# A change to a kernel

A Trainium2 kernel in Tile. Each change is traced through the code before it is run; then its result is given, and at the end why.

## The inputs

From the reference program:

~~~python
D_MODEL = 1024
BATCH = 1
SEQ = 512
DEPTH = 2
HEAD_DIM = 64
HA = 8
DIL_PATTERNS = ((128, 1), (512, 4), (2048, 16))
HB = 4
C_CONV = 512
CONV_K = 31
D_FF = 2816
N_BUCKETS = 32
REL_MAX_DIST = 2048
BLK = 128
MIX_W = 512
A_W = HA * HEAD_DIM
B_W = HB * 2 * HEAD_DIM
IN_W = 3 * A_W + 3 * B_W + 2 * C_CONV
N_BRANCH = 3
EPS = 1e-6
NEG = -1e30
kernel_name = "hybrid_gated_dilated_diff_conformer_block"
_drawn_inputs = setup_inputs
def setup_inputs(seed: int = 0) -> dict:
    key = jax.random.key(seed)
    ks = jax.random.split(key, 20)
    def nrm(k, shape, scale):
        return jax.random.normal(k, shape, jnp.float32) * scale
    D = D_MODEL
    return {
        "x": nrm(ks[0], (BATCH, SEQ, D), 1.0),
        "c": nrm(ks[1], (BATCH, D), 1.0),
        "rel_bias": nrm(ks[2], (N_BUCKETS, HA + HB), 0.2),
        "w_ada": nrm(ks[3], (DEPTH, D, 9 * D), 0.5 * D ** -0.5),
        "b_ada": nrm(ks[4], (DEPTH, 9 * D), 0.02),
        "norm_g": 1.0 + nrm(ks[5], (DEPTH, 3, D), 0.02),
        "w_ffn_in": nrm(ks[6], (DEPTH, 2, D, 2 * D_FF), D ** -0.5),
        "w_ffn_out": nrm(ks[7], (DEPTH, 2, D_FF, D), D_FF ** -0.5),
        "w_in": nrm(ks[8], (DEPTH, D, IN_W), D ** -0.5),
        "qk_gain": 1.0 + nrm(ks[9], (DEPTH, 6, HEAD_DIM), 0.02),
        "lambda_vec": nrm(ks[10], (DEPTH, 4, HEAD_DIM), 0.1),
        "subln_g": 1.0 + nrm(ks[11], (DEPTH, 2 * HEAD_DIM), 0.02),
        "conv_w": nrm(ks[12], (DEPTH, CONV_K, C_CONV), CONV_K ** -0.5),
        "conv_b": nrm(ks[13], (DEPTH, C_CONV), 0.02),
        "conv_ln_g": 1.0 + nrm(ks[14], (DEPTH, C_CONV), 0.02),
        "conv_ln_b": nrm(ks[15], (DEPTH, C_CONV), 0.02),
        "w_branch": nrm(ks[16], (DEPTH, N_BRANCH, MIX_W, D), MIX_W ** -0.5),
        "w_gate": nrm(ks[17], (DEPTH, D, N_BRANCH * D), D ** -0.5),
        "b_gate": nrm(ks[18], (DEPTH, N_BRANCH * D), 0.02),
        "w_out": nrm(ks[19], (DEPTH, D, D), D ** -0.5),
    }
def setup_inputs(seed=0):
    import zlib
    import numpy as np
    out = dict(_drawn_inputs(seed))
    spreads = {}
    factors = {'rel_bias': 3.77,
     'norm_g': 7.26,
     'qk_gain': 8.0,
     'lambda_vec': 8.0,
     'subln_g': 35.401,
     'conv_b': 22.649,
     'conv_ln_g': 42.166,
     'conv_ln_b': 42.043,
     'b_gate': 8.0}
    for name, (base, spread) in spreads.items():
        noise = np.random.default_rng([zlib.crc32(name.encode()), seed]).standard_normal(out[name].shape)
        drawn = base * np.exp(spread * noise) if base else spread * noise
        out[name] = __import__('jax').numpy.asarray(drawn.astype(out[name].dtype))
    for name, factor in factors.items():
        out[name] = (out[name] * factor).astype(out[name].dtype)
    return out
~~~

## The kernel

This version passes the check below. Parts that the changes do not touch are left out, as marked.

~~~python
import math
from collections import deque
from contextlib import ExitStack
import numpy as np
import concourse.bacc as _bacc
import concourse.bass as bass
import concourse.tile as tile
from concourse import mybir
from concourse.bass_utils import run_bass_kernel_spmd
from concourse.masks import make_identity
F32 = mybir.dt.float32
F32R = mybir.dt.float32r
I32 = mybir.dt.int32
AF = mybir.ActivationFunctionType
ALU = mybir.AluOpType
AX = mybir.AxisListType
P = 128
T = 512
D = 1024
KD = 8
L = 2
FT = 22
GROUPS = ((0, 8), (8, 16), (16, 22))
ORDER = (1, 2, 6, 7, 5, 3, 4)
HA = 8
HB = 4
NH = HA + HB
TAPS = 31
EPS = 1e-6
NEG = -1e30
HALF = (slice(0, 256), slice(256, 512))
FULL = slice(0, 512)
PO_BADA = 0
PO_NORM = 72
PO_BGATE = 96
PO_CONVW = 120
PO_CONVB = 244
PO_LNG = 248
PO_LNB = 252
PO_QA = 256
PO_KA = 257
PO_QB = 258
PO_KB = 259
PO_SUB = 260
NPAR = 261
PITCH = 768
AHEAD = 2
def t5_bucket(dist):
    d = np.maximum(dist.astype(np.float32), np.float32(1.0))
    large = 16 + (np.log(d / np.float32(16)) / np.float32(math.log(2048 / 16))
                  * np.float32(16)).astype(np.int32)
    return np.where(dist < 16, dist, np.minimum(large, 31))
def distance_tables():
    d = 511 - np.arange(640)
    oh = np.zeros((32, 640), np.float32)
    ok = d >= 0
    oh[t5_bucket(np.maximum(d, 0))[ok], np.nonzero(ok)[0]] = 1.0
    count = np.where(ok, (d <= 128).astype(int) + (d % 4 == 0) + (d % 16 == 0), 0)
    add = np.zeros((NH, 640), np.float32)
    add[:HA] = np.where(count > 0, np.log(np.maximum(count, 1)), NEG).astype(np.float32)
    add[HA:] = np.where(ok, 0.0, NEG).astype(np.float32)
    return oh, add
class Trunk:
    def __init__(self, tc, ctx, io, stop):
# ... lines 65 to 67 left out
        E = ctx.enter_context
        self.cp = E(tc.tile_pool(name="const", bufs=1))
        self.wp = E(tc.tile_pool(name="weights", bufs=1))
        self.ap_ = E(tc.tile_pool(name="acts", bufs=1))
        self.pp = E(tc.tile_pool(name="psum", bufs=1, space=bass.MemoryType.PSUM))
        self.uid = 0
        self.spare = None
        self.ready = False
        self.zspare = None
        self.pairs = {}
        self.keys = self.plan(stop)
        self.quarters = {}
        self.loaded = deque()
    def name(self, s):
        self.uid += 1
        return f"{s}_{self.uid}"
    def t2k(self, s="t"):
        return self.ap_.tile([P, T], F32, tag="t2k", name=self.name(s), bufs=5)
    def t4k(self, shape, dt, s="t"):
        return self.ap_.tile(shape, dt, tag="t4k", name=self.name(s), bufs=10)
    def small(self, n, s="sm", dt=F32):
        return self.ap_.tile([P, n], dt, tag=f"small{n}", name=self.name(s), bufs=5)
    def act_tiles(self, s):
        return (self.ap_.tile([P, 2, T], F32R, tag="ah", name=self.name(s + "h"), bufs=5),
                self.ap_.tile([P, 2, T], F32R, tag="al", name=self.name(s + "l"), bufs=5))
    def act_pair(self, s):
        if self.spare is None:
            h, lo = self.act_tiles(s)
            self.spare = (h[:, 1, :], lo[:, 1, :])
            return h[:, 0, :], lo[:, 0, :]
        got, self.spare = self.spare, None
        return got
    def z4k(self, s):
        t = self.ap_.tile([P, 2 * (T + TAPS - 1)], F32, tag="z", name=self.name(s), bufs=4)
        return t[:, 0:D]
    def bank(self, tag):
        return self.pp.tile([P, T], F32, tag=tag, name=self.name(tag),
                            bufs={"mm": 4, "s": 3, "o": 1}[tag])
    def plan(self, stop):
        n = 0
        for l in range(L):
            for s in range(3):
                n += 1
                if s == 1:
                    for j in range(4):
                        yield from (("u", l, 4 + j), ("u", l, j))
                    for i in range(8):
                        yield from (("qkv", l, i, sub) for sub in range(4))
                    for br in range(3):
                        for d in range(KD):
                            if d % 2 == 0:
                                yield ("branch", l, br, d // 2)
                            yield ("gate", l, br * 8 + d)
                    yield from (("out", l, d) for d in range(KD))
                else:
                    yield from self.ffn_plan(n, l, s // 2)
                if n == stop:
                    return
    def ffn_blocks(self, n):
        plain = 4 if n == 1 else 2
        out = [("plain", m) for m in range(3 if n == 1 else 0, plain)]
        pend = None
        for j in range(plain // 2, FT // 2):
            out.append(("pair", j))
            if pend is not None:
                out.append(("down", pend))
            pend = {GROUPS[0][1]: 0, GROUPS[1][1]: 1}.get(2 * j + 2)
        return out
    def ffn_plan(self, n, l, f):
        if n == 1:
            yield from (("first", k) for k in range(KD))
        blocks = self.ffn_blocks(n)
        early = False
        for (kind, i), nxt in zip(blocks, blocks[1:] + [("end", 0)]):
            if kind == "plain":
                yield ("in", l, f, i, 0)
                yield ("in", l, f, i, 1)
            elif kind == "down":
                yield from (("down", l, f, i, d) for d in range(KD))
            else:
                for p in ORDER:
                    if p == 1 and early:
                        continue
                    if p == 3 and nxt[0] == "pair":
                        yield ("up", l, f, nxt[1], 1)
                    yield ("up", l, f, i, p)
                early = nxt[0] == "pair"
        yield from (("down", l, f, 2, d) for d in range(KD))
    def source(self, key):
        io, kind = self.io, key[0]
        if kind == "first":
            k = key[1]
            return (io["w_plain"][0, 0, 0:3, :, :, k * P:(k + 1) * P]
                    .rearrange("m g p c -> p (m g) c"), 768)
        if kind == "in":
            return io["w_plain"][key[1], key[2], key[3], key[4]], 1024
        if kind == "down":
            g = key[3]
            return io[f"w_down{g}"][key[1], key[2], key[4]], (GROUPS[g][1] - GROUPS[g][0]) * P
        if kind == "qkv":
            return io["w_qkv"][key[1], key[2], :, key[3] * 768:(key[3] + 1) * 768], 768
        if kind == "branch":
            return io["w_branch"][key[1], key[2], key[3]], 1024
        return io["w_" + kind][key[1], key[2]], 1024
    def load(self):
        key = next(self.keys, None)
        if key is None:
            return
        kind = key[0]
        if kind == "up":
            raw, n = self.block(*key[1:]), 1024
        else:
            src, n = self.source(key)
            raw = self.raw()
            r = raw[:, :n]
            if len(src.shape) == 3:
                r = r.rearrange("p (a b) -> p a b", b=src.shape[2])
            self.nc.sync.dma_start(r, src)
        self.loaded.append((key, *self.halves(key, raw, n)))
    def raw(self):
        return self.wp.tile([P, 1024], F32, tag="wraw", name=self.name("wr"), bufs=5)
    def halves(self, key, raw, n):
        nc = self.nc
        kind = key[0]
        hi = self.wp.tile([P, 1024], F32R, tag="whi", name=self.name("wh"), bufs=3)
        lo = self.wp.tile([P, 1024], F32R, tag="wlo", name=self.name("wl"), bufs=3)
        nc.scalar.activation(hi[:, :n], raw[:, :n], AF.Copy)
        second = (kind == "u" and key[2] == 0) or (kind == "in" and key[3:] == (0, 1))
        eng = nc.gpsimd if kind == "first" or second else nc.vector
        eng.tensor_tensor(lo[:, :n], raw[:, :n], hi[:, :n].bitcast(F32), op=ALU.subtract)
        return hi, lo
    def block(self, l, f, j, p):
        sub = self.nc.vector.tensor_tensor
        if p == 1:
            self.pairs[j] = {}
            for q in (11, 21, 12, 22):
# ... lines 204 to 207 left out
        if p == 6:
# ... lines 209 to 211 left out
            sub(b["t2"], b[22], b["t1"], op=ALU.subtract)
        elif p == 7:
            sub(b[12], b[22], b[12], op=ALU.subtract)
        elif p == 4:
            sub(b[21], b[21], b["t2"], op=ALU.subtract)
        return b[{1: 11, 2: 21, 6: "t2", 7: 12, 5: "t1", 3: 22, 4: 21}[p]]
    def weight(self, *key):
        while len(self.loaded) < AHEAD:
            before = len(self.loaded)
            self.load()
            if len(self.loaded) == before:
                break
        got, hi, lo = self.loaded.popleft()
        assert got == key, (got, key)
        return hi, lo
    def split(self, dst, src):
        hi, lo = dst
        self.nc.scalar.activation(hi, src, AF.Copy)
        self.nc.vector.tensor_tensor(lo, src, hi.bitcast(F32), op=ALU.subtract)
    def mm_steps(self, ps, w, wcol, a, start, stop, rng=FULL):
        nc = self.nc
        ah, al = a
        nc.tensor.matmul(ps[:, rng], w[0][:, wcol], ah[:, rng], start=start, stop=False)
        yield
        nc.tensor.matmul(ps[:, rng], w[1][:, wcol], ah[:, rng], start=False, stop=False)
        yield
        nc.tensor.matmul(ps[:, rng], w[0][:, wcol], al[:, rng], start=False, stop=stop)
        yield
    def mm(self, *args):
        for _ in self.mm_steps(*args):
            pass
    def mmk(self, ps, w, acts, ks, first, last, rng=FULL, base=0):
        for k in ks:
            self.mm(ps, w, slice((k - base) * P, (k - base + 1) * P), acts[k],
                    k == first, k == last, rng)
    def rsqrt(self, v, n):
        nc = self.nc
        y = self.small(n, "rs")
        nh = self.small(n, "nh")
        t = self.small(n, "rt")
        nc.vector.tensor_scalar(y.bitcast(I32), v.bitcast(I32), 1, None, op0=ALU.logical_shift_right)
        nc.vector.tensor_scalar(y.bitcast(I32), y.bitcast(I32), -1.0, float(0x5F3759DF),
                                op0=ALU.mult, op1=ALU.add)
        nc.vector.tensor_scalar(nh, v, -0.5, None, op0=ALU.mult)
        if n <= 2:
            for _ in range(3):
# ... lines 258 to 271 left out
    def token_sum(self, tiles, toks, scale, eps):
        nc = self.nc
        po = self.bank("s")
        n = len(toks)
        for c, t in enumerate(toks):
            for j, a in enumerate(tiles):
                nc.tensor.matmul(po[:, c:c + 1], a[:, t * P:(t + 1) * P], self.ones[:, 0:1],
                                 start=j == 0, stop=j == len(tiles) - 1)
        v = self.small(n, "ts")
        nc.vector.tensor_scalar(v, po[:, 0:n], scale, eps, op0=ALU.mult, op1=ALU.add)
        return v
    def token_bcast(self, col, toks):
        pb = self.bank("s")
        for c, t in enumerate(toks):
            self.nc.tensor.matmul(pb[:, t * P:(t + 1) * P], col[:, c:c + 1].to_broadcast([P, P]),
                                  self.ident, start=True, stop=True)
        return pb
    def setup(self):
        nc, io, cp = self.nc, self.io, self.cp
        self.par = cp.tile([P, L, NPAR], F32, name="par")
        row = self.t4k([P, D], F32, "crow")
        nc.scalar.dma_start(row[0:1, :], io["c"])
        nc.scalar.dma_start(self.par[:, 0, :], io["par"][:, 0, :])
        xt = cp.tile([P, KD, T], F32, name="x")
# ... lines 296 to 298 left out
        self.h = [(cp.tile([P, T], F32R, name=f"hh{k}"), cp.tile([P, T], F32R, name=f"hl{k}"))
                  for k in range(KD)]
        self.acc = cp.tile([P, T], F32, name="ssq")
        self.sq7 = cp.tile([P, T], F32, name="sq7")
        self.ident = cp.tile([P, P], F32, name="ident")
        make_identity(nc, self.ident)
        self.ones = cp.tile([P, 2], F32, name="ones")
        nc.vector.memset(self.ones, 1.0)
        self.mod = [cp.tile([P, 72], F32, name=f"mod{l}") for l in range(L)]
        self.shift = [cp.tile([P, 24], F32, name=f"shift{l}") for l in range(L)]
        self.amp = [cp.tile([P, 24], F32, name=f"amp{l}") for l in range(L)]
        self.res = [cp.tile([P, 24], F32, name=f"res{l}") for l in range(L)]
        nc.scalar.activation(row[0:1, :], row[0:1, :], AF.Silu)
        cb = self.t4k([P, D], F32, "cb")
        for a in range(0, D, T):
            ps = self.bank("mm")
            nc.tensor.matmul(ps, self.ones[0:1, 0:1].to_broadcast([1, P]), row[0:1, a:a + T],
                             start=True, stop=True)
# ... lines 317 to 327 left out
    def p(self, l, o, n=1):
        return self.par[:, l, o:o + n]
    def tables(self):
        nc, io, cp = self.nc, self.io, self.cp
        oh = self.t4k([P, 1024], F32, "oh")
        nc.sync.dma_start(oh[:32, 0:640], io["onehot"])
        nc.sync.dma_start(oh[:32, 640:640 + NH], io["rel_bias"])
        rv = self.t4k([P, 1024], F32, "rv")
        nc.sync.dma_start(rv[:NH, 0:640], io["addtab"])
        for a, n in ((0, 512), (512, 128)):
            ps = self.bank("mm")
            nc.tensor.matmul(ps[:NH, 0:n], oh[:32, 640:640 + NH], oh[:32, a:a + n],
                             start=True, stop=True)
            nc.vector.tensor_tensor(rv[:NH, a:a + n], rv[:NH, a:a + n], ps[:NH, 0:n], op=ALU.add)
        nc.sync.dma_start(io["rvec"], rv[:NH, 0:640])
        for h in range(NH):
            b = io["bias"][h, :, 0:640]
            nc.sync.dma_start(bass.AP(tensor=b.tensor, offset=b.offset, ap=[[PITCH + 1, P], [1, 640]]),
                              io["rvec"][h:h + 1, :].to_broadcast([P, 640]))
        lv = self.t4k([P, 1024], F32, "lv")
        nc.sync.dma_start(lv[:, 0:512], bass.AP(tensor=io["lambda_vec"].tensor, offset=0,
                                                ap=[[0, P], [1, 512]]))
# ... lines 350 to 358 left out
        self.neglam = cp.tile([P, L], F32, name="neglam")
        self.gcol = cp.tile([P, L, 3], F32, name="gcol")
        for l in range(L):
# ... lines 362 to 364 left out
            nc.vector.tensor_scalar(self.neglam[:, l:l + 1], self.neglam[:, l:l + 1], -lam_init,
                                    None, op0=ALU.add)
            for j, (o, c) in enumerate(((PO_QA, 0.125), (PO_QB, 0.125), (PO_SUB, 1.0 - lam_init))):
                nc.gpsimd.tensor_scalar(self.gcol[:, l, j:j + 1], self.p(l, o), c, 0.0,
                                        op0=ALU.mult, op1=ALU.add)
    def cond(self):
        nc = self.nc
        cb = self.t4k([P, D], F32, "cb")
        nc.sync.dma_start(cb, bass.AP(tensor=self.io["c"].tensor, offset=0, ap=[[0, P], [1, D]]))
        nc.scalar.activation(cb, cb, AF.Silu)
        return cb
    def ada(self, cb, l, e):
        nc = self.nc
        w = self.z4k("ada") if self.ready else self.t4k([P, D], F32, "ada")
        nc.sync.dma_start(w, self.io["w_ada"][l, e])
        nc.vector.scalar_tensor_tensor(w, w, 1.0, cb, op0=ALU.mult, op1=ALU.mult,
                                       accum_out=self.mod[l][:, e:e + 1])
    def ada_done(self, l, s, kind, ks=(0, KD)):
        nc = self.nc
        a, b = ks
        m0 = (3 * s + kind) * 8
        m = self.mod[l][:, m0 + a:m0 + b]
        o = slice(8 * s + a, 8 * s + b)
        bias = self.p(l, PO_BADA + m0 + a, b - a)
        if kind == 0:
            nc.vector.tensor_tensor(self.shift[l][:, o], m, bias, op=ALU.add)
        elif kind == 1:
            nc.vector.tensor_tensor(m, m, bias, op=ALU.add)
            nc.vector.scalar_tensor_tensor(self.amp[l][:, o], m, 1.0,
                                           self.p(l, PO_NORM + 8 * s + a, b - a),
                                           op0=ALU.add, op1=ALU.mult)
        else:
            nc.vector.tensor_tensor(self.res[l][:, o], m, bias, op=ALU.add)
            if s != 1:
                nc.vector.tensor_scalar(self.res[l][:, o], self.res[l][:, o], 0.5, None, op0=ALU.mult)
    def ada_jobs(self, l, kinds):
        jobs = []
        for s, kind in kinds:
            for k in range(KD):
                jobs.append(lambda cb, s=s, kind=kind, k=k: self.ada(cb, l, (3 * s + kind) * 8 + k))
            last = jobs.pop()
            jobs.append(lambda cb, last=last, s=s, kind=kind: (last(cb), self.ada_done(l, s, kind)))
        return deque(jobs)
    def ssq(self, k, rng):
        nc = self.nc
        if k == 0:
            nc.scalar.activation(self.acc[:, rng], self.x[k][:, rng], AF.Square)
            return
        if k == KD - 1:
            nc.scalar.activation(self.sq7[:, rng], self.x[k][:, rng], AF.Square)
            return
        sq = self.t2k("sq")
        nc.scalar.activation(sq[:, rng], self.x[k][:, rng], AF.Square)
        nc.vector.tensor_tensor(self.acc[:, rng], self.acc[:, rng], sq[:, rng], op=ALU.add)
    def norm_rstd(self, toks):
        v = self.token_sum([self.acc, self.sq7], toks, 1.0 / D, EPS)
        return self.token_bcast(self.rsqrt(v, len(toks)), toks)
    def quarter(self, k, half):
        q = 10 * (half + 1) + k // 4 + 1
        if q not in self.quarters:
            self.quarters[q] = self.z4k("hq")
        return self.quarters[q][:, (k % 4) * 256:(k % 4) * 256 + 256]
    def norm_h(self, l, s, k, pb, rng, between=None):
        nc = self.nc
        hx = self.t2k("hx")
# ... lines 430 to 434 left out
        nc.scalar.activation(hi[:, rng], hx[:, rng], AF.Identity, bias=b)
        if s != 1:
            for half in range(2):
                if rng in (FULL, HALF[half]):
                    nc.scalar.activation(self.quarter(k, half), hx[:, HALF[half]], AF.Identity, bias=b)
        if between:
            between()
        nc.vector.scalar_tensor_tensor(lo[:, rng], hx[:, rng], b, hi[:, rng].bitcast(F32),
                                       op0=ALU.add, op1=ALU.subtract)
    def norm_half(self, l, s, hf):
        pb = self.norm_rstd((2 * hf, 2 * hf + 1))
        for k in range(KD):
            self.norm_h(l, s, k, pb, HALF[hf])
    def residual(self, l, s, d, ps, rng, stats):
        self.nc.vector.scalar_tensor_tensor(self.x[d][:, rng], ps[:, rng],
                                            self.res[l][:, 8 * s + d:8 * s + d + 1],
                                            self.x[d][:, rng], op0=ALU.mult, op1=ALU.add)
        if stats == "norm":
            self.ssq(d, rng)
        elif stats == "out":
            self.nc.sync.dma_start(self.io["out"][:, d, rng], self.x[d][:, rng])
    def tail(self, l, s, unit, acts, ks, base, stats, nxt):
        a, b = ks
        late = b - 1
        w0, w1 = unit(0), unit(1)
        p0, p1 = self.bank("mm"), self.bank("mm")
        self.mmk(p0, w0, acts, range(a, late), a, late, base=base)
        self.mmk(p1, w1, acts, range(a, late), a, late, base=base)
        self.mmk(p0, w0, acts, (late,), a, late, base=base)
        self.residual(l, s, 0, p0, FULL, stats)
        self.mmk(p1, w1, acts, (late,), a, late, base=base)
        self.residual(l, s, 1, p1, FULL, stats)
        whole = KD - 2 if stats else KD
        for d in range(2, whole):
            w = unit(d)
            ps = self.bank("mm")
            self.mmk(ps, w, acts, range(a, b), a, late, base=base)
            self.residual(l, s, d, ps, FULL, stats)
        if whole < KD:
            ws = [unit(d) for d in (6, 7)]
            pss = [self.bank("mm") for _ in ws]
            for hf in range(2):
                for i in range(2):
                    self.mmk(pss[i], ws[i], acts, range(a, b), a, late, HALF[hf], base=base)
                    self.residual(l, s, 6 + i, pss[i], HALF[hf], stats)
                if nxt:
                    nxt(hf)
    def sums(self):
        tt = self.nc.vector.tensor_tensor
        a11, a12, a21, a22 = (self.quarters[q] for q in (11, 12, 21, 22))
        self.S = {}
        def keep(n, t):
            self.S[n] = (self.t4k([P, D], F32R, "sh"), self.t4k([P, D], F32R, "sl"))
            self.split(self.S[n], t)
        tt(a22, a21, a22, op=ALU.add)
        tt(a21, a11, a21, op=ALU.subtract)
        tt(a11, a22, a11, op=ALU.subtract)
        keep(2, a11)
        keep(3, a21)
        keep(1, a22)
        tt(a12, a12, a11, op=ALU.subtract)
        keep(4, a12)
        self.quarters = {}
    def operand(self, p):
        if p in (1, 2, 4):
            k0, c = {1: (0, 0), 2: (4, 0), 4: (4, 256)}[p]
            return [tuple(a[:, c:c + 256] for a in self.h[k0 + k]) for k in range(4)]
        s = self.S[{3: 4, 5: 1, 6: 2, 7: 3}[p]]
        return [tuple(a[:, k * 256:k * 256 + 256] for a in s) for k in range(4)]
    def product(self, l, f, j, p, bank, first):
        nc = self.nc
        w = self.weight("up", l, f, j, p)
        acts = self.operand(p)
        for mi in range(2):
            o = bank[:, mi * 256:mi * 256 + 256]
            for k in range(4):
                c = slice((mi * 4 + k) * P, (mi * 4 + k + 1) * P)
                for x, (a, b) in enumerate(((0, 0), (1, 0), (0, 1))):
                    nc.tensor.matmul(o, w[a][:, c], acts[k][b], start=first and (mi, k, x) == (0, 0, 0),
                                     stop=(k, x) == (3, 2), skip_group_check=True)
    def pair(self, l, f, j, st, nxt, acts):
        nc = self.nc
        tt = nc.vector.tensor_tensor
        def run(st, j, p, tag, first=True):
            if first:
                st[p] = self.bank(tag)
            self.product(l, f, j, p, st[p], first)
        def snap(name):
            st[name] = self.t2k(name)
            nc.scalar.activation(st[name], st[1], AF.Copy)
        def more(p):
            self.product(l, f, j, p, st[1], False)
        if 1 not in st:
            run(st, j, 1, "mm")
        snap("c11")
        run(st, j, 2, "s")
        tt(st["c11"], st["c11"], st[2], op=ALU.add)
        more(6)
        snap("u2")
        run(st, j, 7, "s")
        more(5)
        snap("c22")
        tt(st["c22"], st["c22"], st[7], op=ALU.add)
        later = {}
        if nxt is not None:
            run(later, nxt, 1, "mm")
        more(3)
        self.product(l, f, j, 4, st[7], False)
        act = self.t4k([P, 2, T], F32, "act")
        halves = [act[:, :, h] for h in HALF]
        def two(t):
            return t.rearrange("p (a b) -> p a b", a=2)
        nc.scalar.activation(st["c11"], st["c11"], AF.Silu)
        tt(halves[0], two(st["c11"]), two(st[1]), op=ALU.mult)
        tt(st["u2"], st["u2"], st[7], op=ALU.add)
        nc.scalar.activation(st["u2"], st["u2"], AF.Silu)
        tt(halves[1], two(st["u2"]), two(st["c22"]), op=ALU.mult)
        hi, lo = self.act_tiles("a")
        self.split((hi, lo), act)
        for i in range(2):
            acts[2 * j + i] = (hi[:, i, :], lo[:, i, :])
        return later
    def ffn(self, n, l, f, ada, cb, stats, nxt, first=None):
        nc, io = self.nc, self.io
        s = 2 * f
        acts = {}
        def finish(m, pg, pu):
            sl = self.t2k("sil")
            nc.scalar.activation(sl, pg, AF.Silu)
            nc.vector.tensor_tensor(sl, sl, pu, op=ALU.mult)
            acts[m] = self.act_pair("a")
            self.split(acts[m], sl)
        def unit(g):
            return lambda d: self.weight("down", l, f, g, d)
        def more(k):
            for _ in range(k):
                if ada:
                    ada.popleft()(cb)
        if first:
            banks = [self.bank(t) for t in ("mm", "mm", "mm", "mm", "s", "s")]
            for k in range(KD):
                w = first(k)
                for j in range(6):
                    self.mm(banks[j], w, slice(j * P, (j + 1) * P), self.h[k], k == 0, k == KD - 1)
            for m in range(3):
                finish(m, banks[2 * m], banks[2 * m + 1])
            self.sums()
            self.ready = True
        early = []
        blocks = self.ffn_blocks(n)
        st = {}
        for (kind, i), after in zip(blocks, blocks[1:] + [("end", 0)]):
            if kind == "plain":
                if i == 0:
                    early = self.head(lambda j: self.weight("in", l, f, j // 2, j % 2))
                    self.sums()
                ps = []
                for j in range(2):
                    if early:
                        ps.append(early.pop(0))
                        continue
                    w = self.weight("in", l, f, i, j)
                    ps.append(self.bank("mm"))
                    self.mmk(ps[j], w, self.h, range(KD), 0, KD - 1)
                finish(i, ps[0], ps[1])
                more(2)
            elif kind == "pair":
                st = self.pair(l, f, i, st, after[1] if after[0] == "pair" else None, acts)
                more(2)
            else:
                a, b = GROUPS[i]
                for d in range(KD):
                    w = unit(i)(d)
                    ps = self.bank("mm")
                    self.mmk(ps, w, acts, range(a, b), a, b - 1, base=a)
                    self.residual(l, s, d, ps, FULL, None)
                    more(2)
        more(len(ada or ()))
        self.tail(l, s, unit(2), acts, GROUPS[2], GROUPS[2][0], stats, nxt)
    def head(self, take):
        ws = [take(j) for j in range(3)]
        ps = [self.bank("mm") for _ in ws]
        for k in range(KD):
            for j in range(3):
                self.mm(ps[j], ws[j], slice(k * P, (k + 1) * P), self.h[k], k == 0, k == KD - 1, HALF[0])
        for j in range(3):
            self.mmk(ps[j], ws[j], self.h, range(KD), 0, KD - 1, HALF[1])
        return ps
    def conv_in(self, l):
        nc, io = self.nc, self.io
        self.up = []
        keys = [("u", l, 4 * h + j) for j in range(4) for h in (1, 0)]
        early = self.head(lambda j: self.weight(*keys[j]))
        for j in range(4):
            ps = []
            for key in keys[2 * j:2 * j + 2]:
                if early:
                    ps.append(early.pop(0))
                    continue
                w = self.weight(*key)
                ps.append(self.bank("mm"))
                self.mmk(ps[-1], w, self.h, range(KD), 0, KD - 1)
            p2, p1 = ps
            u = self.ztile("u", True)
            nc.gpsimd.memset(u[:, 0:TAPS - 1], 0.0)
            sg = self.t2k("sg")
            nc.scalar.activation(sg, p2, AF.Sigmoid)
            nc.vector.tensor_tensor(u[:, TAPS - 1:], sg, p1, op=ALU.mult)
            self.up.append(u)
    def ztile(self, s, pad=False):
        n = T + TAPS - 1
        if self.zspare is None:
            t = self.ap_.tile([P, 2 * n], F32, tag="z", name=self.name(s), bufs=4)
            got, self.zspare = t[:, 0:n], t[:, n:2 * n]
        else:
            got, self.zspare = self.zspare, None
        return got if pad else got[:, 0:T]
    def conv(self, l):
        nc = self.nc
        ca = [self.ztile("ca") for _ in range(4)]
        prod = self.acc
        def tap(eng, j, i):
            w = self.p(l, PO_CONVW + j * TAPS + i)
            u = self.up[j][:, i:i + T]
            if i == 0:
                eng.tensor_scalar(ca[j], u, w, self.p(l, PO_CONVB + j), op0=ALU.mult, op1=ALU.add)
            elif eng is nc.vector:
                eng.scalar_tensor_tensor(ca[j], u, w, ca[j], op0=ALU.mult, op1=ALU.add)
            else:
                eng.tensor_scalar(prod, u, w, 0.0, op0=ALU.mult, op1=ALU.add)
                eng.tensor_tensor(ca[j], ca[j], prod, op=ALU.add)
# ... lines 666 to 709 left out
    def project(self, l, i, st):
        nc, io = self.nc, self.io
        ps = [self.bank("mm") for _ in range(4)]
        for sub in range(4):
            if sub == 3:
                st["qk"] = qk = self.t4k([P, 4, 256], F32, "qk")
                st["v"] = v = self.t4k([P, 2, 4, P], F32R, "v")
            w = self.weight("qkv", l, i, sub)
            for t in range(4):
                for kk in range(2):
# ... lines 720 to 739 left out
    def qk_norm(self, l, i, st):
# ... lines 741 to 755 left out
        h0 = 2 * i if i < 4 else HA + i - 4
        st["G"] = g = self.t4k([P, 2, T], F32, "G")
        for j in range(n):
            nc.sync.dma_start(g[:, j, :], io["bias"][h0 + j, :, P - 1:P - 1 + T])
    def qk_transpose(self, l, i, st, which):
# ... lines 761 to 763 left out
        else:
            g = self.p(l, PO_KA if i < 4 else PO_KB)
        pt = self.bank("s")
        for t in range(4):
            nc.tensor.transpose(pt[:, t * P:(t + 1) * P], st["qk"][:, t, which * P:(which + 1) * P],
                                self.ident)
        r = self.t4k([P, 2, T], F32R, "qT")
        nc.scalar.activation(r[:, 0, :], pt, AF.Copy, scale=g)
        nc.vector.scalar_tensor_tensor(r[:, 1, :], pt, g, r[:, 0, :].bitcast(F32),
                                       op0=ALU.mult, op1=ALU.subtract)
        st["qT" if which == 0 else "kT"] = r
    def scores(self, st, parts, gis, n, dens, pull):
# ... lines 776 to 778 left out
        q, k = st["qT"], st["kT"]
        pss = [self.bank("s") for _ in parts]
        for x, (a, b) in enumerate(((0, 0), (0, 1), (1, 0))):
            for part, ps in zip(parts, pss):
# ... lines 783 to 787 left out
        for ps, gi, den in zip(pss, gis, dens):
# ... lines 789 to 795 left out
    def attention(self, l, i, st, ys, pull, before):
        nc = self.nc
        A = i < 4
# ... lines 799 to 801 left out
        def sa(n):
# ... lines 803 to 807 left out
            if A:
                dat[n] = [e0, e1]
                for j, e in enumerate(dat[n]):
                    nc.vector.tensor_scalar(e[:, 0:w], e[:, 0:w], rd[:, j:j + 1], None, op0=ALU.mult)
                return
            nc.vector.tensor_tensor(rd[:, 1:2], rd[:, 1:2], self.neglam[:, l:l + 1], op=ALU.mult)
            nc.vector.tensor_scalar(e1[:, 0:w], e1[:, 0:w], rd[:, 1:2], None, op0=ALU.mult)
            nc.vector.scalar_tensor_tensor(e0[:, 0:w], e0[:, 0:w], rd[:, 0:1], e1[:, 0:w],
                                           op0=ALU.mult, op1=ALU.add)
            dat[n] = [e0]
        def sb(n, x):
            w = (n + 1) * P
            pt = self.bank("s")
            for kb in range(n + 1):
                ks = slice(kb * P, (kb + 1) * P)
                nc.tensor.transpose(pt[:, ks], dat[n][x][:, ks], self.ident)
            if not A:
                r = self.t4k([P, 2, T], F32R, "pT")
                self.split((r[:, 0, 0:w], r[:, 1, 0:w]), pt[:, 0:w])
                dat[n][x] = r
                return
            g = n // 2
            if n % 2 == 0 and x == 0:
                pT[g] = [[self.t4k([P, 2, 2, 256], F32R, "pT") for _ in range(2)] for _ in range(g + 1)]
            qs = slice((n % 2) * P, (n % 2) * P + P)
            for c in range(g + 1):
                m = min(2, n + 1 - 2 * c)
                self.split([r[:, 0:m, x, qs] for r in pT[g][c]],
                           pt[:, c * 256:c * 256 + m * P].rearrange("p (a b) -> p a b", b=P))
        def pv(g):
            o = self.bank("o").rearrange("p (a b) -> p a b", a=2)
            if g == 0:
                st["y"] = self.act_pair("y")
            v = st["v"]
            last = 2 * g + 1
            for kb in range(last + 1):
                r = slice(P if kb == last else 0, 256)
                hi, lo = pT[g][kb // 2]
                for x, (a, b) in enumerate(((0, hi), (1, hi), (0, lo))):
                    nc.tensor.matmul(o[:, :, r], v[:, a, kb, :], b[:, kb % 2, :, r],
                                     start=kb == 0 and x == 0, stop=kb == last and x == 2)
                    pull(min(x, 1))
            for j in range(2):
                hs = slice(j * 64, j * 64 + 64)
                self.split([a[hs, g * 256:g * 256 + 256] for a in st["y"]], o[hs, j, :])
        def sc(n):
            if n % 2 == 0:
                st["o"] = self.bank("o")
            v = st["v"]
            o = st["o"][:, (n % 2) * 256:(n % 2) * 256 + 256]
# ... lines 858 to 884 left out
        def fin2():
            y = st["y"]
            pt = self.bank("s")
            for t in range(4):
                nc.tensor.transpose(pt[:, t * P:(t + 1) * P], y[:, t * P:(t + 1) * P], self.ident)
            a = self.act_pair("y")
            g = self.gcol[:, l, 2:3]
            nc.scalar.activation(a[0], pt, AF.Copy, scale=g)
            nc.vector.scalar_tensor_tensor(a[1], pt, g, a[0].bitcast(F32),
                                           op0=ALU.mult, op1=ALU.subtract)
            ys.append(a)
        base = pull.count
        def pull_to(n):
            pull(max(0, base + n - pull.count))
        self.qk_transpose(l, i, st, 0)
        pull_to(2)
        self.qk_transpose(l, i, st, 1)
        pull_to(16)
        for n, upto in enumerate((24, 29, 48, 65, 77, 96) if A else (22, 40, 53, 63, 86, 108)):
            if n < 4:
                sa(n)
            if n == 0 and before:
                pull(13)
                before()
            if not A:
                pull(12)
            for j in range(2 if A else 1):
                if A and n in (3, 5) and j == 0:
                    pv(n // 2 - 1)
                if not A and 0 <= n - 2 < 4:
                    sc(n - 2)
                if 0 <= n - 1 < 4:
                    left = base + upto - pull.count
                    pull(max(0, left // (4 - j) if A else left - 2))
                    sb(n - 1, j)
            pull_to(upto)
        fin()
        return None if A else fin2
    def gate(self, l, wbr, d, y, bw, c, z, first):
        nc, io = self.nc, self.io
        gw = self.weight("gate", l, wbr * 8 + d)
        pg = self.bank("mm")
        for k in range(KD):
            yield from self.mm_steps(pg, gw, slice(k * P, (k + 1) * P), self.h[k], k == 0, k == KD - 1)
        pb = self.bank("mm")
        for k in range(4):
            yield from self.mm_steps(pb, bw, slice(c + k * P, c + (k + 1) * P), y[k], k == 0, k == 3)
        sg = self.ztile("z") if first else self.t2k("sg")
        nc.scalar.activation(sg, pg, AF.Sigmoid, bias=self.p(l, PO_BGATE + wbr * 8 + d))
        nc.vector.tensor_tensor(sg, sg, pb, op=ALU.mult)
        if first:
            z[d] = sg
        else:
            nc.vector.tensor_tensor(z[d], z[d], sg, op=ALU.add)
    def gates(self, l, wbr, y, z, first):
        for d in range(KD):
            if d % 2 == 0:
                bw = self.weight("branch", l, wbr, d // 2)
            yield from self.gate(l, wbr, d, y, bw, (d % 2) * 512, z, first)
    def mixer(self, l, stats, nxt):
        nc, io = self.nc, self.io
        self.conv_in(l)
        conv = self.conv(l)
        ya, yb, z = [], [], [None] * KD
        sts = [{} for _ in range(8)]
        def stream():
            for i in range(1, 8):
                yield from self.project(l, i, sts[i])
            yield from self.gates(l, 0, ya, z, True)
        filler = stream()
        def pull(n):
            for _ in range(n):
                next(filler, None)
                pull.count += 1
                if pull.count >= pull.due:
                    pull.due = pull.count + next(conv, 1 << 30)
# ... lines 961 to 963 left out
        pull(70)
        late = None
        for i in range(8):
            late = self.attention(l, i, sts[i], ya if i < 4 else yb, pull, late)
# ... lines 968 to 974 left out
        for a, y in zip(yc, self.yc):
            self.split(a, y)
        for _ in self.gates(l, 1, yb, z, False):
            pass
# ... lines 979 to 981 left out
        for d in range(KD):
            zs[d] = self.act_pair("z")
            self.split(zs[d], z[d])
        self.tail(l, 1, lambda d: self.weight("out", l, d), zs, (0, KD), 0, stats, nxt)
    def run(self, stop=6):
        nc, io = self.nc, self.io
        def modulation(k):
            if k < KD:
                if k:
                    self.ada(cb, 0, 8 + k)
                self.ada(cb, 0, k)
                self.ada_done(0, 0, 1, (k, k + 1))
                self.ada_done(0, 0, 0, (k, k + 1))
        def first(k):
            with self.tc.manual_schedule(engines={mybir.EngineType.DVE}):
                self.norm_h(0, 0, k, pb, FULL, lambda: modulation(k + 1))
            return self.weight("first", k)
        with self.tc.manual_schedule(engines={mybir.EngineType.DVE}):
            cb, pb = self.setup()
            modulation(0)
        nc.sync.dma_start(self.par[:, 1, :], io["par"][:, 1, :])
        ada0 = self.ada_jobs(0, [(0, 2), (1, 0), (1, 1), (1, 2), (2, 0), (2, 1), (2, 2)])
        ada1 = self.ada_jobs(1, [(s, k) for s in range(3) for k in range(3)])
        kept = deque()
        while len(ada1) > 40:
            kept.appendleft(ada1.pop())
        jobs = {1: ada0, 3: ada1, 4: kept}
        n = 0
        for l in range(L):
            for s in range(3):
                n += 1
                end = n == stop
                stats = "out" if end else "norm"
                if end:
                    nxt = None
                else:
                    nl, ns = (l, s + 1) if s < 2 else (l + 1, 0)
                    nxt = lambda hf, nl=nl, ns=ns: self.norm_half(nl, ns, hf)
                if s == 1:
                    self.mixer(l, stats, nxt)
                else:
                    if n in (3, 4):
                        cb = self.cond()
                    self.ffn(n, l, s // 2, jobs.get(n), cb, stats, nxt, first if n == 1 else None)
                    if n == 1:
                        self.tables()
                if end:
                    return
def _col(v):
    return v.reshape(-1, P).T
def _layouts(x, c, rel_bias, w_ada, b_ada, norm_g, w_ffn_in, w_ffn_out, w_in, qk_gain,
             lambda_vec, subln_g, conv_w, conv_b, conv_ln_g, conv_ln_b, w_branch, w_gate,
             b_gate, w_out):
    A = np.ascontiguousarray
# ... lines 1036 to 1044 left out
    wo = w_ffn_out.reshape(L, 2, FT, P, KD, P).transpose(0, 1, 4, 3, 2, 5)
    for g, (a, b) in enumerate(GROUPS):
        f[f"w_down{g}"] = A(wo[:, :, :, :, a:b].reshape(L, 2, KD, P, (b - a) * P))
    w4 = w_in.reshape(L, KD, P, -1)
# ... lines 1049 to 1057 left out
    for l in range(L):
# ... lines 1059 to 1066 left out
        q[:, PO_QA] = np.tile(qk_gain[l, 0], 2)
        q[:, PO_KA] = np.tile(qk_gain[l, 1], 2)
# ... lines 1069 to 1074 left out
def program(arrays, stop=6):
    nc = _bacc.Bacc("TRN2", target_bir_lowering=False, num_devices=1)
    io = {n: nc.dram_tensor(f"in_{n}", a.shape, F32, kind="ExternalInput").ap()
          for n, a in arrays.items()}
    io["out"] = nc.dram_tensor("out_x", [P, KD, T], F32, kind="ExternalOutput").ap()
    with tile.TileContext(nc) as tc, ExitStack() as ctx:
        dp = ctx.enter_context(tc.tile_pool(name="scratch", bufs=1, space=bass.MemoryType.DRAM))
        io["rvec"] = dp.tile([NH, 640], F32, name="rvec")
        io["bias"] = dp.tile([NH, P, PITCH], F32, name="bias")
        Trunk(tc, ctx, io, stop).run(stop)
    return nc
def kernel(**inputs):
    arrays = _layouts(**{n: np.asarray(a) for n, a in inputs.items()})
    nc = program(arrays)
    got = run_bass_kernel_spmd(nc, [{f"in_{n}": a for n, a in arrays.items()}], core_ids=[0])
    o = got.results[0]["out_x"]
    return np.ascontiguousarray(o.transpose(1, 0, 2).reshape(D, T).T)[None]
~~~

## The check

Each version is built for the chip and then run in the instruction-level simulator with its race detector on. The run must end, and the outputs must be finite and agree with the reference within bounds. A version can fail by a data race, a semaphore race, a deadlock, NaN or inf, wrong values, a read of memory that it has not written, or a refusal by the build. The simulator fills memory that was never written with NaN and refuses most reads of bytes that still belong to an earlier tile. Tile gives a tile its slot at its first write; tiles of one tag take their slots in the order in which the code first writes them, while other ready work may be reordered; a deadlock over slots is found when the kernel is built. The race detector takes semaphore waits and drains, with what follows from them, as order. Queue order serves between TensorE's matmuls and transposes, except in the row-tile case below; on another engine it does not order a compute instruction's write after an earlier compute instruction's read, whatever the distance. It also counts as data races, when nothing orders them, two engines on one PSUM bank and 32-partition quadrant, reads included; two matmuls from different row tiles of one tiling mode into one bank and quadrant; and two Pool instructions in which different Q7 cores both read or both write the same 16 partitions, the cores being counted from each operand's start partition. A wait on an engine's compute instruction covers its earlier compute instructions. Most reads of SBUF or PSUM bytes last written under another tensor's name are refused, padding included.

## Change 1, to the kernel above

~~~diff
--- before.py
+++ after.py
@@ -143,13 +143,15 @@
                 yield ("in", l, f, i, 0)
                 yield ("in", l, f, i, 1)
             elif kind == "down":
-                yield from (("down", l, f, i, d) for d in range(KD))
+                yield from (("down", l, f, i, d) for d in range(1, KD))
             else:
                 for p in ORDER:
                     if p == 1 and early:
                         continue
                     if p == 3 and nxt[0] == "pair":
                         yield ("up", l, f, nxt[1], 1)
+                    elif p == 3 and nxt[0] == "down":
+                        yield ("down", l, f, nxt[1], 0)
                     yield ("up", l, f, i, p)
                 early = nxt[0] == "pair"
         yield from (("down", l, f, 2, d) for d in range(KD))
@@ -482,24 +484,23 @@
     def sums(self):
         tt = self.nc.vector.tensor_tensor
         a11, a12, a21, a22 = (self.quarters[q] for q in (11, 12, 21, 22))
-        self.S = {}
-        def keep(n, t):
-            self.S[n] = (self.t4k([P, D], F32R, "sh"), self.t4k([P, D], F32R, "sl"))
-            self.split(self.S[n], t)
         tt(a22, a21, a22, op=ALU.add)
         tt(a21, a11, a21, op=ALU.subtract)
         tt(a11, a22, a11, op=ALU.subtract)
-        keep(2, a11)
-        keep(3, a21)
-        keep(1, a22)
         tt(a12, a12, a11, op=ALU.subtract)
-        keep(4, a12)
+        self.whole = {1: a22, 2: a11, 3: a21, 4: a12}
+        self.S = {}
         self.quarters = {}
+    def summed(self, n):
+        if n not in self.S:
+            self.S[n] = (self.t4k([P, D], F32R, "sh"), self.t4k([P, D], F32R, "sl"))
+            self.split(self.S[n], self.whole[n])
+        return self.S[n]
     def operand(self, p):
         if p in (1, 2, 4):
             k0, c = {1: (0, 0), 2: (4, 0), 4: (4, 256)}[p]
             return [tuple(a[:, c:c + 256] for a in self.h[k0 + k]) for k in range(4)]
-        s = self.S[{3: 4, 5: 1, 6: 2, 7: 3}[p]]
+        s = self.summed({3: 4, 5: 1, 6: 2, 7: 3}[p])
         return [tuple(a[:, k * 256:k * 256 + 256] for a in s) for k in range(4)]
     def product(self, l, f, j, p, bank, first):
         nc = self.nc
@@ -512,7 +513,7 @@
                 for x, (a, b) in enumerate(((0, 0), (1, 0), (0, 1))):
                     nc.tensor.matmul(o, w[a][:, c], acts[k][b], start=first and (mi, k, x) == (0, 0, 0),
                                      stop=(k, x) == (3, 2), skip_group_check=True)
-    def pair(self, l, f, j, st, nxt, acts):
+    def pair(self, l, f, j, st, nxt, acts, between):
         nc = self.nc
         tt = nc.vector.tensor_tensor
         def run(st, j, p, tag, first=True):
@@ -538,6 +539,8 @@
         later = {}
         if nxt is not None:
             run(later, nxt, 1, "mm")
+        elif between:
+            between()
         more(3)
         self.product(l, f, j, 4, st[7], False)
         act = self.t4k([P, 2, T], F32, "act")
@@ -554,6 +557,12 @@
         for i in range(2):
             acts[2 * j + i] = (hi[:, i, :], lo[:, i, :])
         return later
+    def down(self, l, f, g, d, acts):
+        a, b = GROUPS[g]
+        w = self.weight("down", l, f, g, d)
+        ps = self.bank("mm")
+        self.mmk(ps, w, acts, range(a, b), a, b - 1, base=a)
+        self.residual(l, 2 * f, d, ps, FULL, None)
     def ffn(self, n, l, f, ada, cb, stats, nxt, first=None):
         nc, io = self.nc, self.io
         s = 2 * f
@@ -597,17 +606,17 @@
                     ps.append(self.bank("mm"))
                     self.mmk(ps[j], w, self.h, range(KD), 0, KD - 1)
                 finish(i, ps[0], ps[1])
+                if first:
+                    more(2)
+            elif kind == "pair":
+                down = (lambda g=after[1]: self.down(l, f, g, 0, acts)) if after[0] == "down" else None
+                st = self.pair(l, f, i, st, after[1] if after[0] == "pair" else None, acts, down)
+                if first or i > 2:
+                    more(2 if first else 1)
+            else:
                 more(2)
-            elif kind == "pair":
-                st = self.pair(l, f, i, st, after[1] if after[0] == "pair" else None, acts)
-                more(2)
-            else:
-                a, b = GROUPS[i]
-                for d in range(KD):
-                    w = unit(i)(d)
-                    ps = self.bank("mm")
-                    self.mmk(ps, w, acts, range(a, b), a, b - 1, base=a)
-                    self.residual(l, s, d, ps, FULL, None)
+                for d in range(1, KD):
+                    self.down(l, f, i, d, acts)
                     more(2)
         more(len(ada or ()))
         self.tail(l, s, unit(2), acts, GROUPS[2], GROUPS[2][0], stats, nxt)
~~~

### Trace

1. The hunks in order:
   - `ffn_plan`: moves weight key ("down", g, 0) ahead of `up` p=3 of the pair that precedes a down block; the down block then yields d=1..7.
   - `sums`/`summed`/`operand`: the four quarter sums stay in tag "z" tiles (`self.whole`); each hi/lo split into two "t4k" tiles moves to its first use.
   - `pair`: new argument `between`, called before `more(3)` when `nxt is None`.
   - `down`: new method; one "mm" bank, eight activations, and `residual` reading `self.res[l]` and updating `self.x[d]`.
   - `ffn`: `more` becomes conditional; a pair followed by a down block passes a lambda for d=0; the down block runs d=1..7.

2. Key order for n=1. `ffn_blocks(1)` has plain=4, so the list starts ("plain",3), ("pair",2), ("pair",3), ("pair",4), ("down",0). At pair 3, 2j+2=8 sets pend=0, so down 0 follows pair 4. For pair 4, `nxt[0]` is "down", so the plan gives p=1 (already taken early), 2, 6, 7, 5, ("down",0,0), 3, 4. The code runs 1, 2, 6, 7, 5, then `elif between: between()`, then `more(3)` and p=4. The popped keys match the assert in `weight`. Down 1 follows pair 8 the same way. The last pair sees "end", so `between` is None, and the tail takes group 2 with all eight d.

3. Operands of the moved product. `down` for g=0 uses `acts` 0..7. Blocks 0..2 come from `first`, 3 from the plain block, 4..5 from pair 2 and 6..7 from pair 3. All are written before pair 4 starts. For group 1, acts 8..15 come from pairs 4..7, before pair 8. The activations are sound.

4. Banks at that call. Tag "mm" has four slots. Inside pair 4, `st[1]` holds one, and no next pair's bank exists because `nxt is None`. `down` takes one more and releases it after `residual`. `st[2]` and `st[7]` are in "s", with three slots. No shortage arises.

5. Lazy splits. Use order is p=6 → S[2], p=7 → S[3], p=5 → S[1], p=3 → S[4]. The subtraction making a12 reads a11 as already formed, and nothing overwrites a whole tile afterwards, so the values equal the old ones. Eight "t4k" tiles for S, one "act" and the live `cb` make ten, the tag's count.

6. Tag "z" has four slots, all held by quarters until the first pair's splits. For n=3 and 4 the first pair is j=1, and `if first or i > 2` starts ada work at pair 3, after the splits. For n=1, `self.ready` is True, so the plain block's `more(2)` asks for "ada" z tiles before `summed` is reached. Could that deadlock? The ada load waits for a z slot, which is freed by a split later in the code. The split reads the whole tile and writes "t4k"; it needs no result of ada. Tile may reorder other ready work, so weight loads and splits can be scheduled past the waiting DMA. Nothing printed closes a cycle; a strict per-queue order would, but that is not the stated rule. This remains a possible fault, not an established one.

7. The moved residual reads a modulation column: `self.res[l][:, 8 * s + d:8 * s + d + 1]`, here `res[0][:, 0:1]` with l=0, s=0, d=0. Who writes it, and when? `ada_done` with kind 2 writes `self.res[l][:, o]`. `modulation` calls only kinds 1 and 0 for s=0. Kind (0,2) is the first group of `ada0`, and its `ada_done` is attached to that group's last job, the eighth.

8. Counting jobs in code order for n=1:
   - The `first` k loop pops none.
   - Plain 3: `if first: more(2)` gives 2.
   - Pair 2: `more(2 if first else 1)` gives 4.
   - Pair 3 gives 6.
   - Pair 4: `self.pair(...)` runs, including `between()`, and only afterwards does `more(2)` give 8.

   Before the change, the whole down block came after that last `more(2)`, so exactly eight jobs had run before the first residual. Now d=0 runs with six. Jobs seven and eight, and with job eight the write of `res[0][:, 0:8]`, come later in the code.

9. Can anything else have written that column? `res` is created as `cp.tile([P, 24], F32, name=f"res{l}")` with no write beside it. Parts of `setup` are left out; the printed lines fill `res` only in `ada_done`. Could Tile place the later write ahead of the read? It follows dependencies in traced order: a write traced after a read becomes a write-after-read edge, so it cannot supply the value. The read therefore meets bytes without a writer on every schedule. In the simulator these are NaN-filled, never-written bytes; used as the residual's scalar, they would also spoil `x[0]`.

10. Other down blocks. In n=1, down 1 d=0 runs inside pair 8, long after job eight. For n=3, `res[0]` columns 16..23 were completed in n=1 by `more(len(ada or ()))`. For n=4, layer 1's (0,2) lies in the first forty jobs of `ada1`, all flushed in n=3. For n=6, (2,2) is in `kept`, flushed in n=4. Only the first feed-forward is hit.

11. Ranking. The z-slot wait of step 6 is only possible and has a way out by reordering. The read of `res[0][:, 0:1]` before its only printed writer is certain, being fixed by the job count 6 against 8. The forecast is a failure by reading memory that was never written; NaN would be its consequence if the read itself were let through.

Verdict before the run: it reads memory that it has not written, or goes out of bounds (chance of passing: 4 in 100).

### Result

The version read memory that it had not written, or went out of bounds.

~~~text
RuntimeError: Attempt to read data for sbuf tensor res0_113 (id: 35) accessed memory that's uninitialized
~~~

## Trying a fix

Steps 7 to 9 found this fault: `res0_113` is `res[0]`, whose column 0 `down` reads in pair 4 after six of eight jobs. The repair must trace two more jobs earlier. Three per pair give 2 + 3 + 3 = 8, leaving the plain block's z-tile requests alone.

~~~diff
--- before.py
+++ after.py
@@ -613,5 +613,5 @@
                 st = self.pair(l, f, i, st, after[1] if after[0] == "pair" else None, acts, down)
                 if first or i > 2:
-                    more(2 if first else 1)
+                    more(3 if first else 1)
             else:
                 more(2)
~~~

The plain block, pair 2 and pair 3 now trace eight jobs, so `ada_done` with kind 2 writes `res[0][:, 0:8]` before the moved residual. The added ada tiles follow pair 2's four splits, which free all "z" slots. The "t4k" total stays at ten. Later job counts for n=3 and n=4 are unchanged. The build already accepted the slot order before this patch; what remains is the slot order with the ada tiles moved, or a fault later in the run that the first one hid. Chance of passing: 88 in 100.

The patched version passed the check.

The patched version passed in the simulator and was not run on a chip. The patch cures the fault: the true gate column is written before the moved residual reads it, with no check quieted. The early down product and the late splits all stay. It gives up the even spread of two jobs per pair in the first feed-forward, so fewer are left for later blocks.

## Why change 1 failed

A scalar column needs its writer before its reader in code order, since Tile draws its dependencies from that order and cannot supply a value from a later write. That memory must be written before it is read comes from the stated check. In the kernel before the change, the whole down block stood after the pair's own `more(2)`, and that call brought the eighth job; the place of the block was the only protection.

On a chip (not run) the code alone shows harm: the residual would scale its product by whatever bytes lie in that column, so `x[0]` would be wrong.

The trace in hindsight. Step 8 decided it, by the job count at `between()`. Step 7 found the writer and step 9 the missing source. Step 9 leans on left-out lines of `setup`, which it says, and the message bears it out. The open doubt of step 6, ada tiles asking for "z" slots before the quarters are split, is settled: the failing version was built and ran as far as the read, and the patched version keeps the same two jobs ahead of pair 2 and passed, so no slot deadlock arises there.

To carry over. When a change moves a consumer ahead of queued background jobs, count the jobs popped before its new place and compare with the job that writes each operand it reads, scalar columns as well as matmul operands.
